# A change to a kernel

A Trainium2 kernel in raw Bass. Each change is traced through the code before it is run; then its result is given, and at the end why.

## The inputs

From the reference program:

~~~python
D_MODEL = 1024
BATCH = 1
SEQ = 256
DEPTH = 2
N_MIXERS = 2
CONV_WIDTH = 3
ATTN_GROUPS = ((128, 1), (512, 4), (2048, 16))
N_GROUPS = len(ATTN_GROUPS)
HEADS_PER_GROUP = 5
HEAD_DIM = 64
ATTN_WIDTH = N_GROUPS * HEADS_PER_GROUP * HEAD_DIM
ROPE_THETA = 10000.0
D_FF = 2816
N_EXPERTS = 8
TOP_K = 2
D_FF_EXPERT = 2816
RMS_EPS = 1e-6
N_EVEN = (DEPTH + 1) // 2
N_ODD = DEPTH // 2
GRID_W = 64
NA_HEADS = 4
SW_HEADS = 6
SW_KV_HEADS = 2
AX_HEADS = 6
AX_KV_HEADS = 2
MIX_WIDTH = (NA_HEADS + SW_HEADS + AX_HEADS) * HEAD_DIM
NA_WIN_ROWS = 8
NA_WIN_COLS = 16
SW_RADIUS = 128
BLOCK = 128
T5_BUCKETS = 32
T5_MAX_DIST = 128
FFN_HIDDEN = ((8 * D_MODEL + 3 * 256 - 1) // (3 * 256)) * 256
IN_SPLITS = (NA_HEADS * HEAD_DIM, NA_HEADS * HEAD_DIM, NA_HEADS * HEAD_DIM,
             SW_HEADS * HEAD_DIM, SW_KV_HEADS * HEAD_DIM, SW_KV_HEADS * HEAD_DIM,
             AX_HEADS * HEAD_DIM, AX_KV_HEADS * HEAD_DIM, AX_KV_HEADS * HEAD_DIM)
IN_WIDTH = sum(IN_SPLITS)
def setup_inputs(seed=0):
    out = dict(first_inputs(seed))
    for name, value in second_inputs(seed + 1).items():
        if name != "x":
            out[name + "_2"] = value
    return out
def setup_inputs(seed=0):
    import zlib
    import numpy as np
    out = dict(_drawn_inputs(seed))
    spreads = {}
    factors = {'g_attn_2': 8.0,
     'rpb_na_2': 5.952,
     'sink_sw_2': 8.0,
     't5_table_2': 7.857,
     'gq_ax_2': 8.0,
     'gk_ax_2': 8.0,
     'g_group_2': 8.0,
     'g_ffn_2': 8.0,
     'g_final_2': 5.45}
    for name, (base, spread) in spreads.items():
        noise = np.random.default_rng([zlib.crc32(name.encode()), seed]).standard_normal(out[name].shape)
        drawn = base * np.exp(spread * noise) if base else spread * noise
        out[name] = __import__('jax').numpy.asarray(drawn.astype(out[name].dtype))
    for name, factor in factors.items():
        out[name] = (out[name] * factor).astype(out[name].dtype)
    return out
~~~

## The kernel

This version passes the check below. Parts that the changes do not touch are left out, as marked.

~~~python
import math
from contextlib import ExitStack
import concourse.bass as bass
import numpy as np
from concourse import mybir
F32 = mybir.dt.float32
F32R = mybir.dt.float32r
I32 = mybir.dt.int32
U32 = mybir.dt.uint32
ALU = mybir.AluOpType
ACT = mybir.ActivationFunctionType
AXX = mybir.AxisListType.X
P = 128
S = 256
T = S // P
D = 1024
DC = D // P
F = 2816
FW = 256
STEPS = F // FW
FK = FW // P
E = 8
HD = 64
EPS = 1e-6
NEG = -1e30
H1 = 15
HG = 5
W1 = H1 * HD
QKV1 = 3 * W1
QKV2 = 2048
H2 = 16
SW = 128
GW = 64
KH = 4
REL = 2 * S - 1
UNIT = 1024
R = 11
H = 6
AHEAD = 5
LEAD = 4
KR = 96
STEP_UNITS = 4 + FK
FFN_UNITS = STEPS * STEP_UNITS
MOD_W = 1024
MOD_SLOTS = 4
MOD_COLS, MOD_GATE = 2 * DC, DC
# ... lines 47 to 49 left out
N_WO1 = N_QKV1 + 24
N_MOE = N_WO1 + W1 // KR
assert N_MOE % R == 0 and N_MOE % H == 0 and FFN_UNITS % R == 0 and FFN_UNITS % H == 0
N_IN2, N_WO2, N_FFN2 = 0, 16, 24
LAYER_UNITS = N_FFN2 + FFN_UNITS
V_NORM, V_C, V_CONV, V_GA, V_GF, V_GG, V_ROWS = 0, 32, 48, 72, 88, 104, 120
# ... lines 56 to 58 left out
    order = []
# ... lines 60 to 68 left out
    order = []
# ... lines 70 to 75 left out
MOD_FFN_FROM, MOD_FFN_OVER, MOD_SP_LATER = AHEAD + 2, 52, 2
# ... lines 77 to 80 left out
PARTS = 4
PSUM_RESIDUALS = (0, 1, 2, 4, 5, 6, 7)
ROWS_DONE = [4, 8, 12, 16, 24, 28, 32, 36]
# ... lines 84 to 89 stand in the diff
    c = np.zeros((P, C_W), np.float32)
    c[:, C_ID:C_ID + P] = np.eye(P)
# ... lines 92 to 102 left out
    masks = [(k <= q) & (q - k <= 128), (k <= q) & ((q - k) % 4 == 0), (k <= q) & ((q - k) % 16 == 0)]
# ... lines 104 to 121 left out
def build(nc, g, out, ctx):
    def sb(name, shape, dt=F32):
        return ctx.enter_context(nc.sbuf_tensor(name, shape, dt))
    def sem(name):
        return ctx.enter_context(nc.semaphore(name))
    x = sb("x_tokens", [P, T, D])
    xn = sb("x_normed", [P, T, D])
# ... lines 129 to 133 left out
    gu_silu = sb("gu_silu", [P, T, FW])
# ... lines 135 to 142 left out
    raw = landing.enter_context(nc.sbuf_tensor("raw_units", [P, R, UNIT], F32))
    landing.close()
    low = sb("units_low", [P, R, UNIT], F32R)
    whi = sb("units_high", [P, H, UNIT], F32R)
# ... lines 147 to 153 stand in the diff
    flag = sb("flag", [1, 1], I32)
    rwf = sb("router_in", [P, DC, E])
# ... lines 156 to 158 left out
    def mx(name, shape, dt=F32):
        return mixers.enter_context(nc.sbuf_tensor(name, shape, dt))
    qkv = mx("qkv", [P, T * QKV1])
    qkT = mx("qkT", [P, 16, S])
    masks = mx("masks", [P, 3, T, S])
    prob_both = mx("prob", [P, 4 * T * S])
    prob = prob_both[:, 0:2 * T * S].rearrange("p (i t s) -> p i t s", i=2, t=T)
# ... lines 166 to 173 left out
    def ex(name, shape, dt=F32):
# ... lines 175 to 190 left out
    ps = ctx.enter_context(nc.psum_tensor("ps", [P, 8, 512], F32))
    ident = table[:, C_ID:C_ID + P]
    ones = table[:, C_ONE:C_ONE + P]
    scratch = nc.dram_tensor("t5_by_distance", (6, REL), F32).ap()
    rpb_rev = nc.dram_tensor("rpb_reversed", (2 * 4 * 15, 31), F32).ap()
# ... lines 196 to 206 left out
    fa, fb = Flow("A"), Flow("B")
# ... lines 208 to 219 left out
    s_mga, s_mcol = sem("mod_gate_ready"), sem("mod_cols_ready")
    dch = sem("vector_chain")
    ach = sem("scalar_chain")
    s_xn, s_htp, s_hth, s_htl = sem("xn_ready"), sem("hT_in_psum"), sem("hT_high_done"), sem("hT_split")
    s_part, s_res = sem("proj_part_in_psum"), sem("residual_rows_added")
# ... lines 225 to 230 left out
    s_sc_ps, s_max, s_exp = sem("scores_in_psum"), sem("max_ready"), sem("exp_done")
    s_ptp, s_pte, s_pv = sem("probT_in_psum"), sem("probT_out"), sem("pv_in_psum")
    s_y, s_yTp, s_yTh, s_yTl = sem("y_ready"), sem("yT_in_psum"), sem("yT_high"), sem("yT_split")
# ... lines 234 to 239 stand in the diff
    s_rw, s_rwh, s_rws = sem("router_in_s"), sem("router_high_s"), sem("router_split_s")
    s_hb, s_hbe = sem("h_back_in_psum"), sem("h_tokens_ready")
# ... lines 242 to 252 left out
    def rows_source(w, rows=P):
        v = w.rearrange("(k p) n -> p k n", p=rows)
        return lambda n: (v[:, n, :], 1, D)
    def issue_unit(eng, f, n0, k, it, src, rows=P, moe_end=0):
# ... lines 257 to 262 left out
        slot = raw[:rows, n % R, :]
        for dst, s in src(slot):
# ... lines 265 to 292 left out
    def split_high(eng, f, n, it=0, rows=P, width=UNIT):
        sm, v = arrived(f, n, it)
        eng.wait_ge(sm, v)
        if not isinstance(it, int) or n >= H:
            eng.wait_ge(f.used, n - H + 1 + FFN_UNITS * it)
        eng.activation(whi[:rows, n % H, 0:width], raw[:rows, n % R, 0:width], ACT.Copy).then_inc(f.hi, 1)
    def split_low(eng, f, n, it=0, rows=P, width=UNIT):
        eng.wait_ge(f.hi, n + 1 + FFN_UNITS * it)
        eng.tensor_tensor(low[:rows, n % R, 0:width], raw[:rows, n % R, 0:width],
                          whi[:rows, n % H, 0:width].bitcast(F32), ALU.subtract).then_inc(f.lo, 1)
    def product(pe, dst, ah, al, bh, bl, start, stop, **kw):
        pe.matmul(dst, ah, bh, start=start, stop=False, **kw)
        pe.matmul(dst, ah, bl, start=False, stop=False, **kw)
        return pe.matmul(dst, al, bh, start=False, stop=stop, **kw)
    def ffn_source(wg, wu, wd):
        gv, uv = kp(wg), kp(wu)
        def src(k):
            kind, j, u = ORDER[k]
            if kind == "gu":
                def put(slot):
                    v = slot.rearrange("p (a b n) -> p a b n", a=2, b=2)
                    return [(v[:, :, 0, :], gv[:, 2 * u:2 * u + 2, j * FW:(j + 1) * FW]),
                            (v[:, :, 1, :], uv[:, 2 * u:2 * u + 2, j * FW:(j + 1) * FW])]
            else:
                def put(slot):
                    r0 = (j * FK + u) * P
                    return [(slot[:, :], wd[r0:r0 + P, :])]
            return put
        return src
# ... lines 322 to 327 left out
            b = g["b_mod_2"][l:l + 1, s * 3 * D:(s + 1) * 3 * D]
        return w, b
# ... lines 330 to 340 stand in the diff
    def gate_acc(m):
        return gate_acc2 if m == 2 else mod_acc[:, 2 * D:3 * D]
# ... lines 343 to 350 left out
    def _(sp):
        sp.dma_start(table[:, :], g["c_table"]).then_inc(s_table, 16)
        mod_at, gain_gone = [0], []
        def mods(n):
            for q in range(mod_at[0], mod_at[0] + n):
                m, _, k, third = MOD_ORDER[q]
                w = mod_source(m)[0]
                if q >= MOD_SLOTS:
                    sp.wait_ge(s_mused, q - MOD_SLOTS + 1)
                if q >= MOD_BEFORE_SECOND and q % MOD_SLOTS == 0 and not gain_gone:
                    sp.wait_ge(s_fgu, 1)
                    gain_gone.append(q)
# ... lines 363 to 370 stand in the diff
            s = blocks_source(w, width)
            return lambda k: simple(*s(k))
        def rows_of(w, rows=P):
            v = w.rearrange("(k p) n -> p k n", p=rows)
# ... lines 375 to 380 stand in the diff
            if k >= SP_LATER:
                mods(CONV_MODS[k - SP_LATER + AHEAD] if k - SP_LATER + AHEAD < 24 else 1 if k < 29 else 0)
        phase(fa, N_FFN0, FFN_UNITS, ffn_source(g["ffn_w_gate"][0], g["ffn_w_up"][0], g["ffn_w_down"][0]),
              between=2 * (MOD_GATE + MOD_COLS), later=MOD_FFN_FROM + MOD_SP_LATER)
# ... lines 385 to 395 left out
        sp.wait_ge(s_flag, 1)
# ... lines 397 to 402 left out
        sp.wait_ge(s_mused, MOD_BEFORE_SECOND)
        sp.dma_start(mod_in[:, 0, :], g["final_g"].partition_broadcast(P)).then_inc(s_fg, 16)
        for l in range(2):
# ... lines 406 to 415 stand in the diff
        for t in range(T):
            sp.wait_ge(s_fin, t + 1)
            sp.dma_start(out.rearrange("b (t p) d -> p (b t) d", p=P)[:, t, :], x[:, t, :]).then_inc(s_store, 16)
        sp.wait_ge(s_store, 16 * T)
    @block.gpsimd
    def _(pool):
        pool.memset(vecs, 0.0).then_inc(s_vz, 1)
        pool.wait_ge(s_vz, 1)
        rows = [(V_NORM, 32, g["norm_g"].rearrange("a b (k p) -> (a b k) p", p=P)),
# ... lines 425 to 430 left out
        for i, (at, n, src) in enumerate(rows):
# ... lines 432 to 475 left out
        for grp, (c0, v0) in enumerate(((4, 1280), (8, 1920))):
# ... lines 477 to 481 left out
    def key_tiles(second, qt):
# ... lines 483 to 490 stand in the diff
    @block.tensor
    def _(pe):
# ... lines 493 to 500 left out
        pe.matmul(ps[0:6, 6, 0:REL], qkT[0:33, 0, 0:6], qkv[0:33, 0:REL], start=True, stop=True).then_inc(s_bz, 1)
        def sum_cols(m):
            pe.wait_ge(s_mused, mods_done(m, False))
            if m == 0:
                pe.wait_ge(s_cols, 1)
            at = 2 * DC if m == 3 else 0
            for c in range(2 * DC):
                last = pe.matmul(ps[:, 7, at + c:at + c + 1], cols_acc(m)[:, c * P:(c + 1) * P], ones[:, 0:1],
                                 start=True, stop=True)
            last.then_inc(s_mred, 1)
# ... lines 511 to 553 left out
        def project_out(f, n0, chunks, rows, ready, conv=False):
# ... lines 555 to 630 left out
        def attention(a):
            second = a > 0
            heads, order = head_list(second), head_order(second)
            n, i0 = len(heads), HEADS_BEFORE[a]
            pe.wait_ge(s_qte, TRANS_BEFORE[a] + TRANS[a] // 2)
            width = QKV2 if second else QKV1
            pairs = (n + 1) // 2
            pair = lambda p: range(2 * p, min(2 * p + 2, n)) if 0 <= p < pairs else ()
            for p in range(pairs + 2):
                if p and p < pairs:
                    pe.wait_ge(s_max, i0 + 2 * p)
                for qt in range(T):
                    for i in pair(p):
                        qc, qh, kc, kh, _ = heads[order[i]]
                        nk = key_tiles(second, qt) * P
                        last = pe.matmul(ps[:, 4 + i % 2, qt * S:qt * S + nk],
                                         qkT[qh * HD:(qh + 1) * HD, qc, qt * P:(qt + 1) * P],
                                         qkT[kh * HD:(kh + 1) * HD, kc, 0:nk], start=True, stop=True)
                        if qt == T - 1:
                            last.then_inc(s_sc_ps, 1)
                for j in pair(p - 1):
                    pe.wait_ge(s_exp, i0 + j + 1)
                    if j >= 2:
                        pe.wait_ge(s_pte, i0 + j - 1)
                    for qt in range(T):
                        for kt in range(key_tiles(second, qt)):
                            at = (qt * key_tiles(second, 0) + kt) * P
                            last = pe.transpose(ps[:, 6 + j % 2, at:at + P],
                                                prob[:, j % 2, qt, kt * P:(kt + 1) * P], ident)
                    last.then_inc(s_ptp, 1)
                for j in pair(p - 2):
                    pe.wait_ge(s_pte, i0 + j + 1)
                    h = order[j]
                    v = heads[h][4]
                    for qt in range(T):
                        dst = ps[:, 2 * qt + h // 8, (h % 8) * HD:(h % 8 + 1) * HD]
                        nk = key_tiles(second, qt)
                        for kt in range(nk):
                            last = pe.matmul(dst, probT[:, j % 2, qt * key_tiles(second, 0) + kt, :],
                                             qkv[:, kt * width + v:kt * width + v + HD],
                                             start=kt == 0, stop=kt == nk - 1)
                    last.then_inc(s_pv, 1)
# ... lines 673 to 680 stand in the diff
                    c = 2 * pair + i
# ... lines 682 to 685 left out
        def swiglu(f, n0, step0, tiles, it=0, first=(), hooks=None, gate=None):
# ... lines 687 to 763 left out
        swiglu(fa, N_FFN0, 0, T, gate=1)
# ... lines 765 to 846 left out
        done = E + E * more
# ... lines 848 to 850 left out
        for l in range(2):
# ... lines 852 to 867 left out
            pe.wait_ge(s_qd, q0 + 4)
# ... lines 869 to 878 stand in the diff
    @block.scalar
    def _(ac):
        chain = [0]
        def link(ins):
            chain[0] += 1
            ins.then_inc(ach, 1)
            ac.wait_ge(ach, chain[0])
        pos_i = small[:, 96:98].bitcast(I32)
        ac.dma_start(pos_i, g["positions"].rearrange("a (t p) -> p (a t)", p=P), allow_slow_non_contiguous=True).then_inc(s_pos, 16)
        ac.dma_start(qkv[0:33, 0:REL], g["c_buckets"]).then_inc(s_hotb, 16)
# ... lines 889 to 925 left out
        def highs(f, n0, a, b, rows=P, width=UNIT):
            for k in range(a, b):
                split_high(ac, f, n0 + k, 0, rows, width)
        def swiglu(f, n0, step0, tiles, it=0, skip=0, hooks=None, opening=None):
# ... lines 930 to 950 left out
        def attention(a, f, n_out, rows=P):
            second = a > 0
            order = head_order(second)
            n, i0 = len(order), HEADS_BEFORE[a]
            for p in range((n + 1) // 2):
                pair = range(2 * p, min(2 * p + 2, n))
                for i in pair:
                    h = order[i]
                    ac.wait_ge(s_max, i0 + i + 1)
# ... lines 960 to 969 stand in the diff
                        ac.wait_ge(s_pv, i0 + j - 1)
# ... lines 971 to 999 stand in the diff
            chunks = W1 // KR if a == 0 else DC
            for c in range(chunks):
                ac.wait_ge(s_yTp, YP0[a] + c // 2 + 1)
                src = ps[0:w, 4 + (c // 2) % 4, (c % 2) * S:(c % 2 + 1) * S]
                if a == 0:
                    ac.activation(hTh[0:w, c, :], src, ACT.Copy).then_inc(s_yTh, 1)
                else:
                    gcol = V_GG + 8 * (a - 1) + c
                    ac.activation(hTh[0:w, c, :], src, ACT.Copy, scale=cols[:, gcol:gcol + 1]).then_inc(s_yTh, 1)
# ... lines 1009 to 1045 left out
        swiglu(fa, N_FFN0, 0, T, skip=AHEAD, hooks={STEPS: lambda: mod_gate(1)})
# ... lines 1047 to 1053 left out
        for b in range(6):
# ... lines 1055 to 1061 left out
            if b >= 4:
                for pair in range(4 * (b - 4), 4 * (b - 3)):
                    ac.wait_ge(s_qtp, pair + 1)
                    src = ps[:, 4 + pair % 4, :]
# ... lines 1066 to 1068 left out
                    else:
                        ac.activation(qkT[:, 2 * pair, :], src[:, 0:S], ACT.Copy)
# ... lines 1071 to 1077 stand in the diff
        xn_half(3)
        hT_high(3)
# ... lines 1080 to 1084 left out
        ac.activation(rt[:, 6, :, 0:1], rt[:, 5, :, 0:1], ACT.Exp).then_inc(s_lex, 1)
# ... lines 1086 to 1115 left out
        for l in range(2):
# ... lines 1117 to 1126 left out
            xn_half(s)
            if l == 0:
# ... lines 1129 to 1136 stand in the diff
                    pair = PAIRS[1 + l][nth]
                    ac.wait_ge(s_qtp, TRANS_BEFORE[1 + l] + nth + 1)
                    ac.activation(qkT[:, 2 * pair:2 * pair + 2, :].rearrange("p a b -> p (a b)"),
                                  ps[:, 4 + nth % 4, :], ACT.Copy).then_inc(s_qte, 1)
            for b in range(4):
# ... lines 1142 to 1146 left out
                ac.wait_ge(fb.used, n0 + N_IN2 + 4 * b + 4)
                c = ORDER_IN2[b]
                ac.activation(qkv[:, c * 512:(c + 1) * 512], ps[:, 2 * (b % 2), :], ACT.Copy).then_inc(s_qa, 1)
            mod_gate(s)
# ... lines 1151 to 1157 stand in the diff
            squares(ROWS_NORMED if l == 0 else ROWS_DONE[5])
            highs(fb, n0 + N_FFN2, 3, AHEAD)
# ... lines 1160 to 1164 left out
    def _(ve):
        chain = [0]
        def link(ins):
# ... lines 1168 to 1185 stand in the diff
        ve.wait_ge(s_rpi, 16)
        ve.tensor_copy(qkv[0:120, 640:671], qkv[0:120, 600:631][:, ::-1]).then_inc(s_rpr, 1)
# ... lines 1188 to 1195 left out
        c1 = 6.28125
# ... lines 1197 to 1199 left out
        link(ve.scalar_tensor_tensor(out=sin_a, in0=rope_k[:, :, :], scalar=-c1, in1=cos_a, op0=ALU.mult, op1=ALU.add))
        link(ve.scalar_tensor_tensor(out=sin_a, in0=rope_k[:, :, :], scalar=-c2, in1=sin_a, op0=ALU.mult, op1=ALU.add))
        link(ve.scalar_tensor_tensor(out=sin_a, in0=rope_k[:, :, :], scalar=-c3, in1=sin_a, op0=ALU.mult, op1=ALU.add))
# ... lines 1203 to 1208 left out
        def mods(n):
            for q in range(mod_at[0], mod_at[0] + n):
                m, gate, k, third = MOD_ORDER[q]
                if not gate and (k, third) == (0, 0):
                    ve.wait_ge(*((s_bias3, 16) if m == 3 else (s_bias, 16 * (MAIN_COLS.index(m) + 1))))
                if gate and k == 0:
                    ve.wait_ge(*((s_gbias2, 16) if m == 2 else (s_gbias, 16 * (MAIN_GATE.index(m) + 1))))
                ve.wait_ge(s_min[q % MOD_SLOTS], 16 * (q // MOD_SLOTS + 1))
                if k >= 1:
                    ve.wait_ge(s_mused, q if gate else q - 1)
                acc = gate_acc(m) if gate else cols_acc(m)[:, third * MOD_W:(third + 1) * MOD_W]
                at = k if m < 4 else DC + k
                ve.scalar_tensor_tensor(out=acc, in0=mod_in[:, q % MOD_SLOTS, :], scalar=silu_c[:, at:at + 1],
                                        in1=acc, op0=ALU.mult, op1=ALU.add).then_inc(s_mused, 1)
            mod_at[0] += n
        def mod_cols(m):
            ve.wait_ge(s_mred, 4 if m == 2 else m + 1)
            at = 2 * DC if m == 3 else 0
            ve.scalar_tensor_tensor(out=mod_ab[:, m % 2, 0, :], in0=ps[:, 7, at + DC:at + 2 * DC], scalar=1.0,
                                    in1=norm_gain(m), op0=ALU.add, op1=ALU.mult)
            ve.tensor_copy(mod_ab[:, m % 2, 1, :], ps[:, 7, at:at + DC]).then_inc(s_mcol, 1)
        def residual(s, f=None, end=None):
            ve.wait_ge(s_mga, s + 1)
            before = ROWS_DONE[s] - PARTS
            for part in range(PARTS):
                t, half = part // 2, part % 2
                cut = slice(half * 512, (half + 1) * 512)
                src = macc[:, t, cut]
                if f is not None:
                    if part < PARTS - 1:
                        ve.wait_ge(s_part, (PARTS - 1) * PSUM_RESIDUALS.index(s) + part + 1)
                    else:
                        ve.wait_ge(f.used, end)
                    src = ps[:, part, :]
                link(ve.tensor_tensor(xn[:, t, cut], src, gate_bc[:, cut], ALU.mult))
                ve.tensor_tensor(x[:, t, cut], x[:, t, cut], xn[:, t, cut], ALU.add).then_inc(s_res, 1)
            ve.wait_ge(s_res, before + PARTS)
        def summed_rstd(before, done=None):
# ... lines 1247 to 1253 stand in the diff
                                        op0=ALU.mult, op1=ALU.add, accum_out=small[:, t:t + 1]).then_inc(dch, 1)
# ... lines 1255 to 1261 stand in the diff
            else:
                summed_rstd(before, (s_rstd, s + 1))
            ve.tensor_scalar(xn[:, 0, :], x[:, 0, :], small[:, 2:3], None, ALU.mult).then_inc(s_xn, 1)
            ve.tensor_scalar(xn[:, 1, 512:D], x[:, 1, 512:D], small[:, 3:4], None, ALU.mult).then_inc(s_xn, 1)
        def hT_low(s, whole=None, after=None):
            for c in range(DC):
                dst = whole[:, c, :] if whole is not None else act[:, c % 2, :]
# ... lines 1269 to 1279 left out
        def lows(f, n0, a, b, rows=P, width=UNIT):
            for k in range(a, b):
                split_low(ve, f, n0 + k, 0, rows, width)
        def last_two(f, n0, width=UNIT):
            return {3: lambda: lows(f, n0, 3, 4, P, width), 5: lambda: lows(f, n0, 4, AHEAD, P, width)}
        def swiglu(f, n0, step0, tiles, it=0, skip=0, hooks=None, between=0, opening=None):
# ... lines 1286 to 1309 left out
        def rotate(view_a, view_b, cs, sn, shape):
# ... lines 1311 to 1318 left out
            ve.wait_ge(dch, chain[0])
            ve.tensor_tensor(view_a, tmp[0], tmp[1], ALU.subtract).then_inc(dch, 1)
            ve.tensor_tensor(view_b, tmp[2], tmp[3], ALU.add).then_inc(dch, 1)
            chain[0] += 2
            ve.wait_ge(dch, chain[0])
        def rope_first(part):
            for t in range(T):
                v = qkv[:, t * QKV1 + part * W1:t * QKV1 + (part + 1) * W1].rearrange("p (h a b) -> p h a b", h=H1, a=2)
                cs = rope_cs[:, 0, t, :][:, None, :].broadcast_to((P, H1, 32))
# ... lines 1328 to 1346 stand in the diff
                                scalar=8.0, in1=masks[:, 0, :, :].rearrange("p t (a b) -> p (t a) b", b=GW),
                                op0=ALU.mult, op1=ALU.add))
                    ve.wait_ge(s_sc_ps, i0 + i + 1)
                    if i >= 2:
                        ve.wait_ge(s_ptp, i0 + i - 1)
                    for qt in range(T):
                        nk = key_tiles(second, qt) * P
                        if not second:
                            bias = masks[:, h // HG, qt, 0:nk]
                        elif h < 4:
                            bias = gu_silu[:, qt, 0:nk]
                        elif h < 10:
# ... lines 1359 to 1377 stand in the diff
            for pair in range(chunks // 2):
                ve.wait_ge(s_yTh, 2 * YT0[a] + 2 * pair + 2)
                for c in (2 * pair, 2 * pair + 1):
                    src = ps[0:w, 4 + pair % 4, (c % 2) * S:(c % 2 + 1) * S]
                    hi = hTh[0:w, c, :].bitcast(F32)
                    if a == 0:
                        ve.tensor_tensor(hTl[0:w, c, :], src, hi, ALU.subtract).then_inc(s_yTl, 1)
# ... lines 1385 to 1463 left out
        hT_low(1, after=last_two(fa, N_FFN0))
        swiglu(fa, N_FFN0, 0, T, skip=AHEAD, between=2 * (MOD_GATE + MOD_COLS))
# ... lines 1466 to 1470 left out
        hT_low(2, after=last_two(fa, N_QKV1, 960))
        ve.wait_ge(s_rot[1], 1)
        k = AHEAD
        for b in range(6):
# ... lines 1475 to 1480 left out
            if b in (1, 3):
                ve.wait_ge(s_qa, b + 1)
                ve.wait_ge(s_qd, b + 1)
# ... lines 1484 to 1502 stand in the diff
        ve.wait_ge(s_ale, 1)
        link(ve.tensor_tensor(den, al[:, :, 0, :], sm[:, :, 0, :], ALU.mult))
        for grp in (1, 2):
# ... lines 1506 to 1508 left out
        for grp in range(3):
# ... lines 1510 to 1533 stand in the diff
        for t in range(T):
# ... lines 1535 to 1540 left out
        ve.tensor_tensor(rt[:, 0, :, :], rt[:, 4, :, :], rt[:, 7, :, :], ALU.add).then_inc(s_msk, 1)
# ... lines 1542 to 1552 left out
        link(ve.scalar_tensor_tensor(out=rank[:, :, 0:E], in0=ps[:, 6, 0:T * E].rearrange("p (t e) -> p t e", t=T),
                                     scalar=1000.0, in1=rt[:, 0, :, :], op0=ALU.add, op1=ALU.mult))
# ... lines 1555 to 1600 left out
        done = E + E * more
# ... lines 1602 to 1615 left out
        for l in range(2):
# ... lines 1617 to 1624 left out
            else:
                mod_cols(s)
                hT_low(s, after=last_two(fb, n0 + N_IN2))
            mods(sum(spread(MOD_GATE, 16, i) for i in range(AHEAD)))
# ... lines 1629 to 1635 stand in the diff
                ve.wait_ge(s_qd, q0 + 2)
                ax = lambda t: qkv[:, t * QKV2 + 1408:t * QKV2 + 1920].rearrange("p (h d) -> p h d", d=HD)
                sq = lambda t: xn[:, t, 0:512].rearrange("p (h d) -> p h d", d=HD)
                for t in range(T):
# ... lines 1640 to 1646 stand in the diff
                    link(ve.tensor_tensor(ax(t), ax(t), ssx[:, 1, 8 * t:8 * t + 8][:, :, None].broadcast_to((P, 8, HD)), ALU.mult))
                    for kind, h0, h1 in ((0, 0, 6), (1, 6, 8)):
# ... lines 1649 to 1656 left out
            for b in range(4):
# ... lines 1658 to 1661 left out
                ve.wait_ge(fb.used, n0 + N_IN2 + 4 * b + 4)
                c = ORDER_IN2[b]
                ve.tensor_copy(qkv[:, QKV2 + c * 512:QKV2 + (c + 1) * 512], ps[:, 2 * (b % 2) + 1, :]).then_inc(s_qd, 1)
                if b == 1:
                    axial_norm_and_rope()
                    for grp, c in ((0, 1152), (1, 1792)):
                        for t in range(T):
                            at = 2 * QKV2 + (grp * T + t) * P
                            for i in range(2):
                                last = ve.tensor_copy(qkv[:, at + i * HD:at + (i + 1) * HD],
# ... lines 1672 to 1711 stand in the diff
                lows(fb, n0 + LAYER_UNITS + N_IN2, 0, 3)
# ... lines 1713 to 1737 left out
~~~

## The check

Each version is built for the chip and then run in the instruction-level simulator with its race detector on. The run must end, and the outputs must be finite and agree with the reference within bounds. A version can fail by a data race, a semaphore race, a deadlock, NaN or inf, wrong values, a read of memory that it has not written, or a refusal by the build. The simulator fills memory that was never written with NaN and refuses most reads of bytes that still belong to an earlier tile.

## Change 1, to the kernel above

~~~diff
--- before.py
+++ after.py
@@ -84,6 +84,9 @@
 ROWS_NORMED = 20
 HEAD_ORDER = (10, 1, 0, 11, 12, 3, 2, 13, 14, 5, 4, 15, 6, 7, 8, 9)
 BIASED = [h for h in HEAD_ORDER if h < 10]
+HEAD_MODS = [(1, 1, 1, 2, 2, 2, 2, 2), (1, 1, 1, 1, 1, 2, 2, 1), (1, 1, 1, 1, 1, 2, 2, 1)]
+WO1_MODS, ROUTER_MODS, WO2_MODS = 8, 3, 6
+RSQRT_SEED, RSQRT_C, RSQRT_D = 1597177856.0, 1.5324765, 0.532356
 def spread(total, count, k):
     return (k + 1) * total // count - k * total // count if 0 <= k < count else 0
 def constants():
@@ -147,7 +150,7 @@
     small = sb("small", [P, 128])
     xstat = sb("head_stats", [P, 3, T, H2])
     ale = sb("head_weights", [P, T, H2])
-    ssx = sb("sum_squares", [P, 3, 16])
+    ssx = sb("sum_squares", [P, 4, 16])
     rope_cs = sb("rope_cos_sin", [P, 2, T, 32])
     gains = sb("gains", [P, 2, 2, HD])
     sinks = sb("sinks", [P, 2, 6])
@@ -234,6 +237,7 @@
     s_mask = sem("masks_in")
     s_bin = [sem("bias_in0"), sem("bias_in1")]
     s_al, s_ale = sem("lse_ready"), sem("lse_exp_done")
+    s_ho, s_gsq = sem("heads_scaled"), sem("group_squares_summed")
     s_rot = sem("rope_angles"), sem("rope_tables")
     s_fg, s_fgu = sem("final_gain_in"), sem("final_gain_used")
     s_now = sem("rank_gate_copied")
@@ -330,11 +334,13 @@
     def norm_gain(m):
         at = V_NORM + 8 * m if m < 4 else (V_GA, V_GF)[(m - 4) % 2] + 8 * ((m - 4) // 2)
         return cols[:, at:at + DC]
+    GROUPS = ((0, 256), (256, 640), (640, 1024))
     def split_ahead(j):
         if j <= STEPS:
             at = POS["gu", j, 3] + 1 if j < STEPS else POS["down", STEPS - 2, 0]
             return min(at + LEAD, FFN_UNITS)
         return FFN_UNITS
+    HEADS_BEFORE = [0, H1, H1 + H2]
     MAIN_COLS, MAIN_GATE = (0, 1, 2, 4, 5, 6, 7), (0, 1, 3, 4, 5, 6, 7)
     def cols_acc(m):
         return cols_acc3[:, :] if m == 3 else mod_acc[:, 0:2 * D]
@@ -363,8 +369,8 @@
                 sp.dma_start(mod_in[:, q % MOD_SLOTS, :], w[k * P:(k + 1) * P, third * MOD_W:(third + 1) * MOD_W])\
                     .then_inc(s_min[q % MOD_SLOTS], 16)
             mod_at[0] += n
-        def phase(f, n0, count, src, it=0, rows=P, between=0, moe_end=0, later=0):
-            for k in range(count):
+        def phase(f, n0, count, src, it=0, rows=P, between=0, moe_end=0, later=0, first=0):
+            for k in range(first, count):
                 issue_unit(sp, f, n0, k, it, src(k), rows, moe_end)
                 mods(spread(between, MOD_FFN_OVER if count == FFN_UNITS else count, k - later))
         def blocks(w, width):
@@ -375,6 +381,20 @@
             return lambda k: (lambda slot: [(slot[:, :], v[:, k, :])])
         sp.dma_start(x[:, :, :], g["x"].rearrange("b (t p) d -> p (b t) d", p=P)).then_inc(s_x, 16)
         mods(MOD_COLS)
+        def bias_load(a, nth):
+            l = a - 1
+            slot, i = nth % 2, BIASED[nth]
+            if i < 4:
+                for t in range(T):
+                    for r2 in range(2):
+                        off = ((l * 4 + i) * 15 + 7 - (2 * t + r2)) * 31 - 48
+                        src = bass.AP(tensor=rpb_rev.tensor, offset=off, ap=[[1, GW], [31, KH], [1, GW]])
+                        dst = masks[r2 * GW:(r2 + 1) * GW, 1 + slot, t, :].rearrange("p (a b) -> p a b", a=KH)
+                        sp.dma_start(dst, src).then_inc(s_bin[slot], 16)
+            else:
+                for t in range(T):
+                    src = bass.AP(tensor=scratch.tensor, offset=(i - 4) * REL + P * t, ap=[[1, P], [1, S]])
+                    sp.dma_start(masks[:, 1 + slot, t, :], src).then_inc(s_bin[slot], 16)
         conv_in, conv_out = blocks(g["conv_w_in"][0], 512), rows_of(g["conv_w_out"][0])
         for k in range(32):
             issue_unit(sp, fa, N_CONV_IN, k, 0, conv_in(k) if k < 24 else conv_out(k - 24))
@@ -406,10 +426,24 @@
             n0 = l * LAYER_UNITS
             phase(fb, n0 + N_IN2, 16, lambda k: blocks(g["w_in_2"][l], 512)(4 * ORDER_IN2[k // 4] + k % 4),
                   between=MOD_GATE, moe_end=N_MOE + E * FFN_UNITS + E * FFN_UNITS * more)
+            ffn2 = ffn_source(g["w_gu_2"][l][:, 0:F], g["w_gu_2"][l][:, F:2 * F], g["w_down_2"][l])
+            sp.wait_ge(s_res, ROWS_DONE[2] + PARTS)
+            sp.wait_ge(s_max, HEADS_BEFORE[1 + l])
+            bias_load(1 + l, 0)
+            bias_load(1 + l, 1)
             phase(fb, n0 + N_WO2, 8, rows_of(g["w_o_2"][l]))
-            mods(MOD_COLS)
-            phase(fb, n0 + N_FFN2, FFN_UNITS,
-                  ffn_source(g["w_gu_2"][l][:, 0:F], g["w_gu_2"][l][:, F:2 * F], g["w_down_2"][l]),
+            mods(HEAD_MODS[1 + l][0] + HEAD_MODS[1 + l][1])
+            phase(fb, n0 + N_FFN2, 3, ffn2)
+            for p in range(H2 // 2):
+                for i in (2 * p, 2 * p + 1):
+                    h = HEAD_ORDER[i]
+                    if h < 10 and BIASED.index(h) + 2 < 10:
+                        sp.wait_ge(s_max, HEADS_BEFORE[1 + l] + i + 1)
+                        bias_load(1 + l, BIASED.index(h) + 2)
+                if p + 2 < H2 // 2:
+                    mods(HEAD_MODS[1 + l][p + 2])
+            mods(WO2_MODS)
+            phase(fb, n0 + N_FFN2, FFN_UNITS, ffn2, first=3,
                   between=MOD_GATE + (MOD_COLS if l == 0 else 0), later=MOD_FFN_FROM + MOD_SP_LATER)
         sp.wait_ge(s_mused, len(MOD_ORDER))
         sp.dma_start(mod_in[:, 0, :], g["g_final_2"].partition_broadcast(P)).then_inc(s_fg, 16)
@@ -483,8 +517,9 @@
         return T if second or qt else 1
     def head_order(second):
         return HEAD_ORDER if second else tuple(range(H1))
-    HEADS_BEFORE = [0, H1, H1 + H2]
     YT0 = [0, 5, 9]
+    Y_BEFORE = [0, 4, 10]
+    Y_READY = [(2, 2, 4, 4, 4), (2, 4, 6, 6), (2, 4, 6, 6)]
     TRANS = [16, 14, 14]
     TRANS_BEFORE = [0, 8, 15]
     PAIRS = [tuple(range(8)), (4, 5, 6, 0, 1, 2, 3), (4, 5, 6, 0, 1, 2, 3)]
@@ -673,8 +708,8 @@
         def y_transposes(a):
             w = KR if a == 0 else P
             chunks = W1 // KR if a == 0 else DC
-            pe.wait_ge(s_y, a + 1)
             for pair in range(chunks // 2):
+                pe.wait_ge(s_y, Y_BEFORE[a] + Y_READY[a][pair])
                 if pair >= 4:
                     pe.wait_ge(s_yTl, 2 * YT0[a] + 2)
                 for i in range(2):
@@ -869,10 +904,9 @@
             qk_transposes(1 + l, 5, 7)
             pe.wait_ge(s_mga, s + 1)
             attention(1 + l)
-            sum_cols(s + 1)
-            pe.wait_ge(s_mcol, s + 2)
             y_transposes(1 + l)
             project_out(fb, n0 + N_WO2, DC, P, lambda k: (s_yTl, 2 * YT0[1 + l] + k + 1))
+            sum_cols(s + 1)
             normed_T(s + 1)
             first_ht = HT(s + 1)
             swiglu(fb, n0 + N_FFN2, l * STEPS, T, gate=s + 1)
@@ -960,10 +994,8 @@
                     for qt in range(T):
                         nk = key_tiles(second, qt) * P
                         last = ac.activation(prob[:, i % 2, qt, 0:nk], prob[:, i % 2, qt, 0:nk], ACT.Exp,
-                                             bias=negm(qt, h), scale=0.125, accum_out=sums(qt, h))
+                                             bias=negm(qt, h), scale=-1.0, accum_out=sums(qt, h))
                     last.then_inc(s_exp, 1)
-                    if second and h < 10 and BIASED.index(h) + 2 < 10:
-                        bias_load(a, BIASED.index(h) + 2)
                 for j in pair:
                     ac.wait_ge(s_ptp, i0 + j + 1)
                     if j >= 2:
@@ -971,29 +1003,12 @@
                     w = (key_tiles(second, 0) + key_tiles(second, 1)) * P
                     ac.activation(probT[:, j % 2, :, :].rearrange("p a b -> p (a b)")[:, 0:w],
                                   ps[:, 6 + j % 2, 0:w], ACT.Copy).then_inc(s_pte, 1)
-                for i in pair:
-                    if i < AHEAD:
-                        split_high(ac, f, n_out + i, 0, rows)
+                if p < AHEAD:
+                    split_high(ac, f, n_out + p, 0, rows)
         def negm(qt, i):
             return xstat[:, 0, qt, i:i + 1]
         def sums(qt, i):
             return xstat[:, 1, qt, i:i + 1]
-        def bias_load(a, nth):
-            l = a - 1
-            slot, i = nth % 2, BIASED[nth]
-            if nth < 2 and l:
-                ac.wait_ge(s_max, HEADS_BEFORE[a])
-            if i < 4:
-                for t in range(T):
-                    for r2 in range(2):
-                        off = ((l * 4 + i) * 15 + 7 - (2 * t + r2)) * 31 - 48
-                        src = bass.AP(tensor=rpb_rev.tensor, offset=off, ap=[[1, GW], [31, KH], [1, GW]])
-                        dst = masks[r2 * GW:(r2 + 1) * GW, 1 + slot, t, :].rearrange("p (a b) -> p a b", a=KH)
-                        ac.dma_start(dst, src).then_inc(s_bin[slot], 16)
-            else:
-                for t in range(T):
-                    src = bass.AP(tensor=scratch.tensor, offset=(i - 4) * REL + P * t, ap=[[1, P], [1, S]])
-                    ac.dma_start(masks[:, 1 + slot, t, :], src).then_inc(s_bin[slot], 16)
         YP0 = YT0
         def yT_high(a):
             w = KR if a == 0 else P
@@ -1071,7 +1086,7 @@
                         ac.activation(qkT[0:HD, 2 * pair + 1, :], src[0:HD, S:2 * S], ACT.Copy).then_inc(s_qte, 1)
         attention(0, fa, N_WO1, KR)
         ac.wait_ge(s_al, 1)
-        ac.activation(ale[:, :, 0:H1], ale[:, :, 0:H1], ACT.Exp, scale=0.125).then_inc(s_ale, 1)
+        ac.activation(ale[:, :, 0:H1], ale[:, :, 0:H1], ACT.Exp, scale=-1.0).then_inc(s_ale, 1)
         yT_high(0)
         highs(fa, N_WO1, AHEAD, W1 // KR, KR)
         squares(ROWS_DONE[1])
@@ -1129,8 +1144,6 @@
                 highs(fb, n0 + N_IN2, 2, AHEAD)
             hT_high(s)
             ac.dma_start(masks[:, 0, :, :], g["c_masks"][:, 3]).then_inc(s_mask, 16)
-            bias_load(1 + l, 0)
-            bias_load(1 + l, 1)
             k = AHEAD
             def transposed(first, end):
                 for nth in range(first, end):
@@ -1151,7 +1164,13 @@
             transposed(4, 7)
             attention(1 + l, fb, n0 + N_WO2)
             ac.wait_ge(s_al, 2 + l)
-            ac.activation(ale[:, :, 0:6], ale[:, :, 0:6], ACT.Exp, scale=0.125).then_inc(s_ale, 1)
+            ac.activation(ale[:, :, 0:6], ale[:, :, 0:6], ACT.Exp).then_inc(s_ale, 1)
+            for nth, (out_of, t, grp) in enumerate(((1, 0, 0), (2, 1, 0), (3, 0, 1), (3, 0, 2), (4, 1, 1))):
+                c0, c1 = GROUPS[grp]
+                ac.wait_ge(s_ho, 4 * l + out_of)
+                ac.activation(qkT[:, 4 + 2 * nth:6 + 2 * nth, :].rearrange("p a b -> p (a b)")[:, 0:c1 - c0],
+                              xn[:, t, c0:c1], ACT.Square, scale=(c1 - c0) ** -0.5, accum_out=ssx[:, 0, 2 * grp + t:2 * grp + t + 1])\
+                    .then_inc(s_gsq, 1)
             yT_high(1 + l)
             highs(fb, n0 + N_WO2, AHEAD, 8)
             highs(fb, n0 + N_FFN2, 0, 3)
@@ -1168,18 +1187,22 @@
             chain[0] += 1
             ins.then_inc(dch, 1)
             ve.wait_ge(dch, chain[0])
-        def rsqrt(v, y, b, done=None):
-            link(ve.tensor_scalar(b.bitcast(I32), v.bitcast(I32), 1, None, ALU.arith_shift_right))
-            link(ve.tensor_scalar(y.bitcast(I32), b.bitcast(I32), -1.0, float(0x5F3759DF), ALU.mult, ALU.add))
-            for i in range(3):
-                link(ve.scalar_tensor_tensor(out=b, in0=y, scalar=-0.5, in1=v, op0=ALU.mult, op1=ALU.mult))
-                link(ve.tensor_tensor(b, b, y, ALU.mult))
-                last = ve.scalar_tensor_tensor(out=y, in0=b, scalar=1.5, in1=y, op0=ALU.add, op1=ALU.mult)
-                if i < 2 or done is None:
-                    link(last)
-                else:
-                    last.then_inc(done[0], 1)
-                    ve.wait_ge(*done)
+        def rsqrt(v, y, b, w, done=None):
+            link(ve.tensor_scalar(y.bitcast(I32), v.bitcast(I32), -0.5, RSQRT_SEED, ALU.mult, ALU.add))
+            link(ve.scalar_tensor_tensor(out=b, in0=y, scalar=-RSQRT_D, in1=v, op0=ALU.mult, op1=ALU.mult))
+            link(ve.tensor_tensor(b, b, y, ALU.mult))
+            link(ve.scalar_tensor_tensor(out=y, in0=b, scalar=RSQRT_C, in1=y, op0=ALU.add, op1=ALU.mult))
+            ve.tensor_scalar(w, y, 0.375, None, ALU.mult).then_inc(dch, 1)
+            chain[0] += 1
+            link(ve.tensor_tensor(b, y, v, ALU.mult))
+            link(ve.tensor_tensor(b, b, y, ALU.mult))
+            link(ve.scalar_tensor_tensor(out=b, in0=b, scalar=-10.0 / 3.0, in1=b, op0=ALU.add, op1=ALU.mult))
+            last = ve.scalar_tensor_tensor(out=y, in0=b, scalar=5.0, in1=w, op0=ALU.add, op1=ALU.mult)
+            if done is None:
+                link(last)
+            else:
+                last.then_inc(done[0], 1)
+                ve.wait_ge(*done)
         ve.memset(qkT[32:33, 0, 0:6], 1.0)
         ve.wait_ge(s_vt, 1)
         ve.tensor_copy(cols[:, :], ps[:, 7, 0:V_ROWS]).then_inc(s_cols, 1)
@@ -1247,7 +1270,7 @@
             ve.wait_ge(s_sq, before + PARTS)
             link(ve.scalar_tensor_tensor(out=small[:, 0:2], in0=small[:, 100:102], scalar=EPS, in1=small[:, 102:104],
                                          op0=ALU.add, op1=ALU.add))
-            rsqrt(small[:, 0:2], small[:, 2:4], small[:, 4:6], done)
+            rsqrt(small[:, 0:2], small[:, 2:4], small[:, 4:6], small[:, 6:8], done)
         def token_rstd(done):
             for t in range(T):
                 ve.tensor_tensor_reduce(out=xn[:, t, :], in0=x[:, t, :], in1=x[:, t, :], scale=1.0, scalar=0.0,
@@ -1255,7 +1278,7 @@
             chain[0] += T
             ve.wait_ge(dch, chain[0])
             link(ve.tensor_scalar(small[:, 0:2], small[:, 0:2], 1.0 / D, EPS, ALU.mult, ALU.add))
-            rsqrt(small[:, 0:2], small[:, 2:4], small[:, 4:6], done)
+            rsqrt(small[:, 0:2], small[:, 2:4], small[:, 4:6], small[:, 6:8], done)
         def norm(s, before=None):
             if before is None:
                 token_rstd((s_rstd, s + 1))
@@ -1328,19 +1351,19 @@
                 sn = rope_cs[:, 1, t, :][:, None, :].broadcast_to((P, H1, 32))
                 rotate(v[:, :, 0, :], v[:, :, 1, :], cs, sn, (P, H1, 32))
         BIN = [[0], [0]]
-        def attention(a, extra=lambda i: None):
+        def attention(a, beside):
             second = a > 0
             order = head_order(second)
             n, i0 = len(order), HEADS_BEFORE[a]
-            l = a - 1
-            for i in range(n + 1):
-                if i < n:
+            for p in range((n + 1) // 2):
+                for i in range(2 * p, min(2 * p + 2, n)):
                     h = order[i]
                     slot = BIASED.index(h) % 2 if second and h < 10 else 0
                     if second and h < 10:
                         BIN[slot][0] += 64 if h < 4 else 32
                         ve.wait_ge(s_bin[slot], BIN[slot][0])
                         if h < 4:
+                            ve.wait_ge(s_max, i0 + i)
                             link(ve.scalar_tensor_tensor(
                                 out=gu_silu[:, :, :].rearrange("p t (a b) -> p (t a) b", b=GW),
                                 in0=masks[:, 1 + slot, :, :].rearrange("p t (a b) -> p (t a) b", b=GW)[:, :, ::-1],
@@ -1359,19 +1382,24 @@
                             bias = masks[:, 1 + slot, qt, ::-1]
                         else:
                             bias = act[:, qt, 0:nk]
-                        ve.tensor_tensor_reduce(out=prob[:, i % 2, qt, 0:nk], in0=ps[:, 4 + i % 2, qt * S:qt * S + nk],
-                                                in1=bias, scale=1.0, scalar=-3e38, op0=ALU.add, op1=ALU.max,
-                                                accum_out=xstat[:, 2, qt, h:h + 1]).then_inc(dch, 1)
-                    chain[0] += T
-                    ve.wait_ge(dch, chain[0])
-                    if second and 4 <= h < 10:
-                        link(ve.tensor_scalar(xstat[:, 2, :, h], xstat[:, 2, :, h], small[:, 16 + h:17 + h], None, ALU.max))
-                    ve.tensor_scalar(xstat[:, 0, :, h], xstat[:, 2, :, h], -0.125, None, ALU.mult).then_inc(s_max, 1)
-                if i % 2 and i < n:
-                    extra(i - 1)
-                if i % 2 or i >= n - 1:
-                    extra(i)
-            ve.wait_ge(s_pv, i0 + n)
+                        least = small[:, 16 + h:17 + h] if second and 4 <= h < 10 else 3e38
+                        ins = ve.tensor_tensor_reduce(
+                            out=prob[:, i % 2, qt, 0:nk], in0=ps[:, 4 + i % 2, qt * S:qt * S + nk], in1=bias,
+                            scale=-0.125, scalar=least, op0=ALU.add, op1=ALU.min, accum_out=xstat[:, 0, qt, h:h + 1])
+                        if qt < T - 1:
+                            ins.then_inc(dch, 1)
+                            chain[0] += 1
+                        else:
+                            ins.then_inc(s_max, 1)
+                beside(p)
+            ve.wait_ge(dch, chain[0])
+            ve.wait_ge(s_max, i0 + n)
+        def beside_heads(a, f, n0, rows=P):
+            def beside(p):
+                mods(HEAD_MODS[a][p])
+                if 1 <= p <= AHEAD:
+                    split_low(ve, f, n0 + p - 1, 0, rows)
+            return beside
         def yT_low(a):
             w = KR if a == 0 else P
             chunks = W1 // KR if a == 0 else DC
@@ -1484,19 +1512,15 @@
                 rope_first(b // 2)
                 ve.memset(small[:, 8 + b // 2:9 + b // 2], 0.0).then_inc(s_q, 1)
         ve.wait_ge(s_mask, 16)
-        def beside_heads(i):
-            mods(spread(MOD_GATE + MOD_COLS, H1 + 1, i))
-            if 1 <= i <= AHEAD:
-                split_low(ve, fa, N_WO1 + i - 1, 0, KR)
-        attention(0, beside_heads)
-        mxs = xstat[:, 2, :, 0:H1].rearrange("p t (g h) -> p t g h", g=3)
+        attention(0, beside_heads(0, fa, N_WO1, KR))
+        mxs = xstat[:, 0, :, 0:H1].rearrange("p t (g h) -> p t g h", g=3)
         al = ale[:, :, 0:H1].rearrange("p t (g h) -> p t g h", g=3)
         sm = xstat[:, 1, :, 0:H1].rearrange("p t (g h) -> p t g h", g=3)
         top = small[:, 16:16 + T * HG].rearrange("p (t h) -> p t h", t=T)
         den = small[:, 32:32 + T * HG].rearrange("p (t h) -> p t h", t=T)
         tmp = small[:, 48:48 + T * HG].rearrange("p (t h) -> p t h", t=T)
-        link(ve.tensor_tensor(top, mxs[:, :, 0, :], mxs[:, :, 1, :], ALU.max))
-        link(ve.tensor_tensor(top, top, mxs[:, :, 2, :], ALU.max))
+        link(ve.tensor_tensor(top, mxs[:, :, 0, :], mxs[:, :, 1, :], ALU.min))
+        link(ve.tensor_tensor(top, top, mxs[:, :, 2, :], ALU.min))
         for grp in range(3):
             last = ve.tensor_tensor(al[:, :, grp, :], mxs[:, :, grp, :], top, ALU.subtract)
         last.then_inc(s_al, 1)
@@ -1510,24 +1534,29 @@
             ve.tensor_tensor(al[:, :, grp, :], al[:, :, grp, :], den, ALU.mult).then_inc(dch, 1)
         chain[0] += 3
         ve.wait_ge(dch, chain[0])
-        def heads_out(n):
-            for t in range(T):
-                for b in range(2):
-                    h0, h1 = 8 * b, min(8 * b + 8, n)
-                    last = ve.tensor_tensor(
+        def heads_out(a, done):
+            order = head_order(a > 0)
+            n = len(order)
+            for b in range(2):
+                h0, h1 = 8 * b, min(8 * b + 8, n)
+                ve.wait_ge(s_pv, HEADS_BEFORE[a] + 1 + max(order.index(h) for h in range(h0, h1)))
+                for t in range(T):
+                    ve.tensor_tensor(
                         xn[:, t, h0 * HD:h1 * HD].rearrange("p (h d) -> p h d", d=HD),
                         ps[:, 2 * t + b, 0:(h1 - h0) * HD].rearrange("p (h d) -> p h d", d=HD),
-                        ale[:, t, h0:h1][:, :, None].broadcast_to((P, h1 - h0, HD)), ALU.mult)
-            return last
-        heads_out(H1).then_inc(s_y, 1)
+                        ale[:, t, h0:h1][:, :, None].broadcast_to((P, h1 - h0, HD)), ALU.mult).then_inc(done, 1)
+        heads_out(0, s_y)
         yT_low(0)
-        lows(fa, N_WO1, AHEAD, W1 // KR, KR)
+        for k in range(AHEAD, W1 // KR):
+            split_low(ve, fa, N_WO1 + k, 0, KR)
+            mods(spread(WO1_MODS, W1 // KR - AHEAD, k - AHEAD))
         residual(2, fa, N_MOE)
         norm(3, ROWS_DONE[1])
         ve.memset(macc[:, :, :], 0.0).then_inc(s_macc, 1)
         ve.memset(hotT[:, :].bitcast(F32), 0.0).then_inc(s_hTe, 1)
         ve.memset(now[:, :, :], 0.0).then_inc(s_mz, 1)
         hT_low(3, hf)
+        mods(ROUTER_MODS)
         ve.wait_ge(s_lg, 1)
         link(ve.tensor_copy(rt[:, 1, :, :], ps[:, 7, 0:T * E].rearrange("p (t e) -> p t e", t=T)))
         i8 = table[:, C_I8:C_I8 + E]
@@ -1629,7 +1658,7 @@
             for i in range(2):
                 link(ve.memset(act[:, i, :], 0.0))
             ve.wait_ge(s_small[2], 16)
-            link(ve.tensor_scalar(small[:, 20:26], sinks[:, l, :], 8.0, None, ALU.mult))
+            link(ve.tensor_scalar(small[:, 20:26], sinks[:, l, :], -1.0, None, ALU.mult))
             q0 = 6 + 4 * l
             def axial_norm_and_rope():
                 ve.wait_ge(s_qa, q0 + 2)
@@ -1640,7 +1669,7 @@
                     link(ve.tensor_tensor(sq(t), ax(t), ax(t), ALU.mult))
                     link(ve.reduce_sum(ssx[:, 0, 8 * t:8 * t + 8], sq(t), AXX))
                 link(ve.tensor_scalar(ssx[:, 0, :], ssx[:, 0, :], 1.0 / HD, EPS, ALU.mult, ALU.add))
-                rsqrt(ssx[:, 0, :], ssx[:, 1, :], ssx[:, 2, :])
+                rsqrt(ssx[:, 0, :], ssx[:, 1, :], ssx[:, 2, :], ssx[:, 3, :])
                 ve.wait_ge(s_small[0], 16)
                 ve.wait_ge(s_small[1], 16)
                 for t in range(T):
@@ -1672,40 +1701,32 @@
                                                       qkv[:, t * QKV2 + c + (1 - i) * HD:t * QKV2 + c + (2 - i) * HD])
                     last.then_inc(s_q, 1)
             ve.wait_ge(s_mask, 16 * (2 + l))
-            def beside_heads(i):
-                mods(spread(MOD_COLS, H2 + 1, i))
-                if 1 <= i <= AHEAD:
-                    split_low(ve, fb, n0 + N_WO2 + i - 1)
-            attention(1 + l, beside_heads)
-            for t in range(T):
-                last = ve.tensor_scalar(ale[:, t, 0:6], xstat[:, 2, t, 4:10], -1.0, None, ALU.mult)
-                link(last)
-                last = ve.tensor_tensor(ale[:, t, 0:6], ale[:, t, 0:6], small[:, 20:26], ALU.add)
-            last.then_inc(s_al, 1)
+            attention(1 + l, beside_heads(1 + l, fb, n0 + N_WO2))
+            ve.tensor_tensor(ale[:, :, 0:6], xstat[:, 0, :, 4:10], sinks[:, l, :][:, None, :].broadcast_to((P, T, 6)),
+                             ALU.add).then_inc(s_al, 1)
             ve.wait_ge(s_ale, 2 + l)
             link(ve.tensor_tensor(xstat[:, 1, :, 4:10], xstat[:, 1, :, 4:10], ale[:, :, 0:6], ALU.add))
             link(ve.reciprocal(ale[:, :, :], xstat[:, 1, :, :]))
-            link(heads_out(H2))
-            groups = ((0, 256), (256, 640), (640, 1024))
-            for i, (c0, c1) in enumerate(groups):
+            heads_out(1 + l, s_ho)
+            ve.wait_ge(s_ho, 4 * (l + 1))
+            c0, c1 = GROUPS[2]
+            link(ve.tensor_tensor_reduce(out=qkT[:, 0:2, :].rearrange("p a b -> p (a b)")[:, 0:c1 - c0],
+                                         in0=xn[:, 1, c0:c1], in1=xn[:, 1, c0:c1], scale=1.0 / (c1 - c0), scalar=0.0,
+                                         op0=ALU.mult, op1=ALU.add, accum_out=ssx[:, 0, 5:6]))
+            ve.wait_ge(s_gsq, 5 * (l + 1))
+            link(ve.tensor_scalar(ssx[:, 0, 0:6], ssx[:, 0, 0:6], EPS, None, ALU.add))
+            rsqrt(ssx[:, 0, 0:6], ssx[:, 1, 0:6], ssx[:, 2, 0:6], ssx[:, 3, 0:6])
+            for i, (c0, c1) in enumerate(GROUPS):
                 for t in range(T):
-                    link(ve.tensor_tensor_reduce(out=qkT[:, 0:4, :].rearrange("p a b -> p (a b)")[:, 0:c1 - c0],
-                                                 in0=xn[:, t, c0:c1], in1=xn[:, t, c0:c1], scale=1.0, scalar=0.0,
-                                                 op0=ALU.mult, op1=ALU.add, accum_out=ssx[:, 0, 2 * i + t:2 * i + t + 1]))
-                link(ve.tensor_scalar(ssx[:, 0, 2 * i:2 * i + 2], ssx[:, 0, 2 * i:2 * i + 2], 1.0 / (c1 - c0), EPS,
-                                      ALU.mult, ALU.add))
-            rsqrt(ssx[:, 0, 0:6], ssx[:, 1, 0:6], ssx[:, 2, 0:6])
-            mod_cols(s + 1)
-            for i, (c0, c1) in enumerate(groups):
-                for t in range(T):
-                    last = ve.tensor_scalar(xn[:, t, c0:c1], xn[:, t, c0:c1], ssx[:, 1, 2 * i + t:2 * i + t + 1], None,
-                                            ALU.mult)
-            last.then_inc(s_y, 1)
+                    ve.tensor_scalar(xn[:, t, c0:c1], xn[:, t, c0:c1], ssx[:, 1, 2 * i + t:2 * i + t + 1], None,
+                                     ALU.mult).then_inc(s_y, 1)
             yT_low(1 + l)
-            lows(fb, n0 + N_WO2, AHEAD, 8)
-            lows(fb, n0 + N_FFN2, 0, 3)
+            for k in range(AHEAD, 8 + 3):
+                split_low(ve, fb, n0 + N_WO2 + k)
+                mods(spread(WO2_MODS, 6, k - AHEAD))
             residual(s, fb, n0 + N_FFN2)
             norm(s + 1, ROWS_NORMED if l == 0 else ROWS_DONE[5])
+            mod_cols(s + 1)
             hT_low(s + 1, after=last_two(fb, n0 + N_FFN2))
             swiglu(fb, n0 + N_FFN2, l * STEPS, T, skip=AHEAD, between=MOD_GATE + (MOD_COLS if l == 0 else 0))
             if l == 0:
~~~

### Trace

**Step 1. Hunks in order.**
- Constants: `HEAD_MODS`, `WO1_MODS`, `ROUTER_MODS`, `WO2_MODS`, rsqrt constants. `ssx` grows by 64 bytes per partition. New semaphores `s_ho`, `s_gsq`.
- SP takes over `bias_load` (`masks[:,1+slot]`, `s_bin`) and spreads the second-model mods.
- PE: `s_y` per pair; `sum_cols(s+1)` (bank 7) moves behind `project_out`; the `s_mcol` wait goes.
- ScalarE: Exp scale -1; bias loads removed; highs by pair; five Square sums into `ssx`, scratch in `qkT[4:14]`.
- VectorE: new `rsqrt`, negated-minimum attention, `beside_heads`, `heads_out` by bank, group squares, `mod_cols(s+1)` after `norm`.

**Step 2. Do mod counts match?** `MOD_GATE`=8, `MOD_COLS`=16. Attention 0: 13+8+3=24, as before. Second model: 10+6=16. SP: `HEAD_MODS` entries 0 and 1, then p+2 for p=0..5, then 6, also 16. `spread(8,5,·)` and `spread(6,6,·)` sum to 8 and 6. Equal.

**Step 3. Can SP and VectorE block each other in the head loop?** SP mod q waits `s_mused >= q-3`. Before waiting for pair p's `s_max`, SP has issued mods through pair p+1, so `beside(p)` has its data. After pair p, SP issues through C(p+2), needing C(p+2)-4 done. VectorE reaches C(p) without further loads, and C(p+2)-C(p) is at most 4 (2+2). No cycle. The three FFN units need raw slots of units n0+13..15, input-projection units used before attention. Units 3 onward follow WO2's mods; VectorE needs only WO2 units 5..7 and the three FFN units, which are already issued.

**Step 4. First-model phase.** SP's WO1 lines are left out. If 24 mods spread over 10 units, unit 9 follows 21 mods and needs 17 consumed; VectorE has 13+6=19 before `split_low` of unit 9. Unit 4 needs about 5 and VectorE has 9. The last three mods run after `hT_low(3, hf)`. Would PE want them before its hT(3) work? The separate `cols_acc3` and `gate_acc2` suggest those were formed earlier and that these mods serve later sublayers. PE's position for that sum is left out, so this stays open.

**Step 5. Bias slots.** `BIASED` is [1,0,3,2,5,4,6,7,8,9]. Load nth=2 goes to slot 0 after `s_max >= i0+2`, and head 1 is i=1, so the slot's reader is finished. Increments are 4×16=64 for h<4 and 32 otherwise, matching `BIN`. Each slot has one load in flight. First loads wait `s_res >= 16` (residual 3, past the MoE) and `s_max >= 15`; layer 1 waits 31, every reader of the previous layer. DRAM writers of `scratch` and `rpb_rev` are in left-out lines. SP has by then waited for input-projection unit use, which follows ScalarE's highs in layer 0, so it stands behind early ScalarE work.

**Step 6. Attention values.** The output is -0.125(s+bias) and the accumulator its minimum, -0.125·max. Exp with scale -1 and that bias gives exp(0.125(s-max)). A mask of -1e30 becomes +1.25e29, so exp is 0. `least` is `small[:,20:26]` = -sink for h 4..9, and min(-0.125max, -sink) is the old clamp. `ale` = sink + xstat0, exponentiated with scale 1: correct. First model: al = own minus minimum, nonnegative, scale -1: correct. Only in0 is in PSUM. The per-partition scalar as initial value is a `[P,1]` operand, a kind VectorE reads.

**Step 7. Does the shortened chain leave a same-engine hazard?** The qt=0 op increments `dch`; qt=1 increments `s_max`. The Trainium skill's vector engine page warns that the DRAIN does not protect a read-after-write. `gu_silu` is rewritten only after `s_max >= i0+i`, so its earlier reader has finished; its own write is linked before use. Prob reuse waits `s_ptp >= i0+i-1`. Reads of `xstat[:,0]` after the loop follow waits on `dch` and `s_max`. Nothing uncovered.

**Step 8. heads_out before all PV is done.** In `HEAD_ORDER`, heads 0..7 end at index 13, so b=0 waits for 14. It reads banks 0 and 2; PE may still write heads 8 and 9, at `2*qt + h//8`, banks 1 and 3. First model: wait 8, same split. No bank is shared, which matters because the skill's PSUM page makes any same-bank, same-quadrant overlap an error. b=1 waits for the last head.

**Step 9. y counts.** First model: 4 increments. Pairs cover 192 columns; pair 1 ends at 384 (needs 2), pair 2 reaches 576 (needs 4): (2,2,4,4,4). Second: 6 increments; pair ends 256, 512, 768, 1024 need 2,4,6,6. Bases 0, 4, 10 follow. Banks 4..7 are free: every `s_max` precedes `s_y`, and PE has waited for every `s_pte`.

**Step 10. Group squares.** `s_ho` counts: b0t0=1, b0t1=2, b1t0=3, b1t1=4. (t0,g0)→1, (t1,g0)→2, (t0,g1) crosses column 512→3, (t0,g2)→3, (t1,g1)→4. Columns 0,1,2,4,3 come from ScalarE and 5 from VectorE after `s_ho >= 4(l+1)`. Scale c^-0.5 squared is 1/c. Scratch reaches index 14 of 16, 384 ≤ 512 wide, disjoint from VectorE's 0:2. The scaling of `xn` follows `s_gsq >= 5(l+1)`.

**Step 11. rsqrt.** The seed is v·-0.5 + 1597177856, a multiple of 128, so exact in fp32; rounding of the integers is negligible. With z=vy², the first step √z(1.5325-0.5324z) gives about 0.999 to 1.001. The second is 0.375(z²-10z/3+5) = 1.875-1.25z+0.375z², third order, leaving less than 1e-8. Each dependent op is linked; `w`'s increment is counted and earlier on the engine than the later waits. `small[:,6:8]` overlaps no printed use.

**Step 12. Moved column sums.** PE writes bank 7 after `project_out` waited for every `s_yTl`, so y readers of bank 7 are finished. VectorE's sixteenth mod comes before `residual`, so `sum_cols` is not starved. `mod_cols(s+1)` now reads bank 7 after `norm`, when `s_xn` lets PE start `normed_T(s+1)`. Does that write bank 7 without waiting for `s_mcol`? The body is left out. The visible `mod_cols(s); hT_low(s, ...)` pair is the same arrangement, which makes a wait there plausible but does not prove it. ScalarE's `hT_high` has the same dependency on `mod_ab`.

**Step 13. Weighing.** No printed line yields a fault; values, counts, slots and banks agree. The riskiest new access is VectorE's read of bank 7 beside `normed_T`, whose guard is unseen; a bank race would come first if it were absent, then a deadlock over the three late router mods. The riskiest printed access, `heads_out` beside PV, closes at `ve.wait_ge(s_pv, ...)` and the `h // 8` bank split. The forecast is a pass, with that reserve.

Verdict before the run: it passes the check (chance of passing: 68 in 100).

### Result

The version passed the check. It also gave the right result on a Trainium2 chip.

## Why change 1 passed

A near version failed with a data race:

~~~text
RaceCondition: Single-core race (core 0)
WRITE(gu_silu) without proper synchronization with prior op READ(gu_silu) which is DVE instruction #1521, but this WRITE is only synchronized with DVE instructions through #1520.
[cut]
~~~

From that version to this one:

~~~diff
--- before.py
+++ after.py
@@ -1166,9 +1166,9 @@
             ac.wait_ge(s_al, 2 + l)
             ac.activation(ale[:, :, 0:6], ale[:, :, 0:6], ACT.Exp).then_inc(s_ale, 1)
-            for out_of, t, grp in ((1, 0, 0), (2, 1, 0), (3, 0, 1), (3, 0, 2), (4, 1, 1)):
+            for nth, (out_of, t, grp) in enumerate(((1, 0, 0), (2, 1, 0), (3, 0, 1), (3, 0, 2), (4, 1, 1))):
                 c0, c1 = GROUPS[grp]
                 ac.wait_ge(s_ho, 4 * l + out_of)
-                ac.activation(qkT[:, 4:6, :].rearrange("p a b -> p (a b)")[:, 0:c1 - c0], xn[:, t, c0:c1], ACT.Square,
-                              scale=(c1 - c0) ** -0.5, accum_out=ssx[:, 0, 2 * grp + t:2 * grp + t + 1])\
+                ac.activation(qkT[:, 4 + 2 * nth:6 + 2 * nth, :].rearrange("p a b -> p (a b)")[:, 0:c1 - c0],
+                              xn[:, t, c0:c1], ACT.Square, scale=(c1 - c0) ** -0.5, accum_out=ssx[:, 0, 2 * grp + t:2 * grp + t + 1])\
                     .then_inc(s_gsq, 1)
             yT_high(1 + l)
@@ -1364,4 +1364,5 @@
                         ve.wait_ge(s_bin[slot], BIN[slot][0])
                         if h < 4:
+                            ve.wait_ge(s_max, i0 + i)
                             link(ve.scalar_tensor_tensor(
                                 out=gu_silu[:, :, :].rearrange("p t (a b) -> p (t a) b", b=GW),
~~~

The easiest place to break is `gu_silu`, the bias tile rebuilt for each head with `h < 4`. The old loop waited on `dch` after both reductions of a head. The new one counts the `qt` 0 reduction in `dch` and gives the `qt` 1 reduction only `ins.then_inc(s_max, 1)`, and VectorE no longer waits at once for either.

In second-model order, i=1 (head 1) is followed by i=2 (head 0). Head 0's bias is loaded up front, so its `s_bin` wait implies nothing about head 1's last read. The `s_sc_ps` wait stands after the rewrite, and `mods` waits only on `s_mused`, `s_min` and the bias semaphores of the modulation, none of which counts these reductions. The near version therefore wrote `gu_silu` with its readers unordered. The other lines that differ, the separate ScalarE scratch areas in `qkT`, do not touch `gu_silu`. The message says so: a READ at #1521, synchronized only through #1520. Likely #1520 is head 1's own rewrite, whose `link` is the last wait on `dch` before head 0's rewrite, and #1521 the `qt` 0 reduction; the message does not say which instructions these are.

Here `ve.wait_ge(s_max, i0 + i)` covers all i earlier heads: each count comes from a head's `qt` 1 reduction, which follows its `qt` 0 one, so both reads are complete. The old kernel was protected by `chain[0] += T` and its wait.

The deciding rule, that program order on VectorE does not order a write after an earlier read, comes from the message. The vector engine page measures only read-after-write. The near version on a chip: not run.

The trace in hindsight. The forecast was right. Step 7 decided it: "`gu_silu` is rewritten only after `s_max >= i0+i`, so its earlier reader has finished", which is the pair of the near version's message. Step 4 guessed that 24 mods spread over 10 units, and where PE needs the last three; step 5 left the writers of `scratch` and `rpb_rev` unseen; step 12 guessed a guard on bank 7 in `normed_T`. The simulator pass shows no deadlock and no reported race in those places, and the chip run gave the right result, though neither prints the lines.

To carry over. When a change moves an engine's last read of a reused tile from a semaphore it waits on at once to one it waits on later, check that the next write of that tile on the same engine waits for the new semaphore first.
